# Wide two-tile PSUM accumulation for the MoBA and retention q/k projections, with early evacuation to SBUF and regrouped hi/lo matmuls

A Trainium2 kernel in Tile, reviewed for correctness before it was run.

## The reference

~~~python
import jax, jax.numpy as jnp
from jax import lax
import numpy as np
D_MODEL = 2048
BATCH = 1
SEQ = 256
DEPTH = 1
RET_HEADS = 4
RET_HEAD_DIM = 256
RET_WIDTH = RET_HEADS * RET_HEAD_DIM
RET_CHUNK = 128
RET_ROPE_THETA = 10000.0
MOBA_HEADS = 8
MOBA_HEAD_DIM = 128
MOBA_WIDTH = MOBA_HEADS * MOBA_HEAD_DIM
MOBA_BLOCK = 256
MOBA_TOPK = 3
MOBA_Q_CHUNK = 64
ROPE_THETA = 500000.0
ROT_DIM = MOBA_HEAD_DIM // 4
D_FF = 5632
CONV_WIDTH = 3
EPS = 1e-6
IN_SIZES = (RET_WIDTH, RET_WIDTH, RET_WIDTH, RET_WIDTH,
            MOBA_WIDTH, MOBA_WIDTH, MOBA_WIDTH,
            D_MODEL, D_MODEL)
IN_TOTAL = sum(IN_SIZES)
kernel_name = "hybrid_retention_moba_convffn"
def rmsnorm(x, w):
    xf = x.astype(jnp.float32)
    y = xf * lax.rsqrt(jnp.mean(xf * xf, axis=-1, keepdims=True) + EPS)
    return (y * w.astype(jnp.float32)).astype(x.dtype)
def rotary(x, rot_dim, theta):
    S = x.shape[1]
    pos = jnp.arange(S, dtype=jnp.float32)
    inv_freq = jnp.asarray(theta, jnp.float32) ** (-jnp.arange(0, rot_dim, 2, dtype=jnp.float32) / rot_dim)
    ang = pos[:, None] * inv_freq[None, :]
    cos = jnp.cos(ang)[None, :, None, :]
    sin = jnp.sin(ang)[None, :, None, :]
    xr = x[..., :rot_dim].astype(jnp.float32)
    x1, x2 = jnp.split(xr, 2, axis=-1)
    rot = jnp.concatenate([x1 * cos - x2 * sin, x2 * cos + x1 * sin], axis=-1).astype(x.dtype)
    return jnp.concatenate([rot, x[..., rot_dim:]], axis=-1)
def retention(q, k, v):
    B, S, H, dk = q.shape
    dv = v.shape[-1]
    C = RET_CHUNK
    N = S // C
    q = q.astype(jnp.float32)
    k = k.astype(jnp.float32) * (dk ** -0.5)
    v = v.astype(jnp.float32)
    log_g = jnp.log1p(-jnp.exp2(-5.0 - jnp.arange(H, dtype=jnp.float32)))
    i = jnp.arange(C, dtype=jnp.float32)
    diff = i[:, None] - i[None, :]
    causal = diff >= 0
    decay = jnp.where(causal[None], jnp.exp(log_g[:, None, None] * jnp.where(causal, diff, 0.0)[None]), 0.0)
    xi = jnp.exp(log_g[:, None] * (i[None, :] + 1.0))
    zeta = jnp.exp(log_g[:, None] * (C - 1.0 - i[None, :]))
    g_chunk = jnp.exp(log_g * C)
    def to_chunks(t):
        return t.reshape(B, N, C, H, t.shape[-1]).transpose(1, 0, 3, 2, 4)
    def step(state, xs):
        qc, kc, vc = xs
        scores = jnp.einsum('bhqd,bhkd->bhqk', qc, kc) * decay[None]
        inner = jnp.einsum('bhqk,bhkd->bhqd', scores, vc)
        cross = jnp.einsum('bhqd,bhde->bhqe', qc, state) * xi[None, :, :, None]
        new_state = state * g_chunk[None, :, None, None] + jnp.einsum(
            'bhkd,bhke->bhde', kc * zeta[None, :, :, None], vc)
        return new_state, inner + cross
    init = jnp.zeros((B, H, dk, dv), jnp.float32)
    _, out = lax.scan(step, init, (to_chunks(q), to_chunks(k), to_chunks(v)))
    return out.transpose(1, 0, 3, 2, 4).reshape(B, S, H, dv)
def moba_attention(q, k, v):
    B, S, H, d = q.shape
    dtype = q.dtype
    BS = MOBA_BLOCK
    Cq = MOBA_Q_CHUNK
    NB = -(-S // BS)
    S_pad = NB * BS
    NQ = S // Cq
    topk = min(MOBA_TOPK, NB)
    scale = d ** -0.5
    qh = q.transpose(0, 2, 1, 3)
    pad = ((0, 0), (0, 0), (0, S_pad - S), (0, 0))
    kb = jnp.pad(k.transpose(0, 2, 1, 3), pad).reshape(B, H, NB, BS, d)
    vb = jnp.pad(v.transpose(0, 2, 1, 3), pad).reshape(B, H, NB, BS, d)
    kmean = jnp.mean(kb.astype(jnp.float32), axis=3)
    q_all = qh.reshape(B, H, NQ, Cq, d).transpose(0, 2, 1, 3, 4).reshape(B * NQ, H, Cq, d)
    b_idx = jnp.repeat(jnp.arange(B, dtype=jnp.int32), NQ)
    n_idx = jnp.tile(jnp.arange(NQ, dtype=jnp.int32), B)
    hh = jnp.arange(H)[:, None, None]
    def step(args):
        qc, b, n = args
        kb_b, vb_b, km_b = kb[b], vb[b], kmean[b]
        q0 = n * Cq
        cb = q0 // BS
        qpos = q0 + jnp.arange(Cq)
        bscore = jnp.einsum('hqd,hnd->hqn', qc.astype(jnp.float32), km_b)
        past = jnp.arange(NB) < cb
        bscore = jnp.where(past[None, None, :], bscore, -jnp.inf)
        _, idx = lax.top_k(bscore, topk)
        valid = idx < cb
        k_sel = kb_b[hh, idx]
        v_sel = vb_b[hh, idx]
        s_sel = jnp.einsum('hqd,hqnkd->hqnk', qc, k_sel, preferred_element_type=jnp.float32) * scale
        s_sel = jnp.where(valid[..., None], s_sel, -jnp.inf).reshape(H, Cq, topk * BS)
        k_own = lax.dynamic_index_in_dim(kb_b, cb, axis=1, keepdims=False)
        v_own = lax.dynamic_index_in_dim(vb_b, cb, axis=1, keepdims=False)
        s_own = jnp.einsum('hqd,hkd->hqk', qc, k_own, preferred_element_type=jnp.float32) * scale
        kpos = cb * BS + jnp.arange(BS)
        s_own = jnp.where((kpos[None, :] <= qpos[:, None])[None], s_own, -jnp.inf)
        p = jax.nn.softmax(jnp.concatenate([s_sel, s_own], axis=-1), axis=-1).astype(dtype)
        p_sel = p[..., :topk * BS].reshape(H, Cq, topk, BS)
        p_own = p[..., topk * BS:]
        o = jnp.einsum('hqnk,hqnkd->hqd', p_sel, v_sel) + jnp.einsum('hqk,hkd->hqd', p_own, v_own)
        return o.astype(dtype)
    out = lax.map(step, (q_all, b_idx, n_idx))
    return out.reshape(B, NQ, H, Cq, d).transpose(0, 1, 3, 2, 4).reshape(B, S, H * d)
def causal_dwconv(u, w, b):
    S = u.shape[1]
    up = jnp.pad(u, ((0, 0), (CONV_WIDTH - 1, 0), (0, 0)))
    y = b
    for j in range(CONV_WIDTH):
        y = y + w[j] * up[:, j:j + S]
    return y
def setup_inputs(seed: int = 0) -> dict:
    key = jax.random.key(seed)
    ks = jax.random.split(key, 14)
    f32 = jnp.float32
    def normal(k, shape, scale):
        return jax.random.normal(k, shape, f32) * scale
    def gain(k, shape):
        return 1.0 + 0.05 * jax.random.normal(k, shape, f32)
    return {
        "x": jax.random.normal(ks[0], (BATCH, SEQ, D_MODEL), f32),
        "attn_norm_w": gain(ks[1], (DEPTH, D_MODEL)),
        "w_in": normal(ks[2], (DEPTH, D_MODEL, IN_TOTAL), D_MODEL ** -0.5),
        "ret_norm_w": gain(ks[3], (DEPTH, RET_WIDTH)),
        "w_ret_up": normal(ks[4], (DEPTH, RET_WIDTH, D_MODEL), RET_WIDTH ** -0.5),
        "w_moba_up": normal(ks[5], (DEPTH, MOBA_WIDTH, D_MODEL), MOBA_WIDTH ** -0.5),
        "w_out": normal(ks[6], (DEPTH, D_MODEL, D_MODEL), D_MODEL ** -0.5),
        "ffn_norm_w": gain(ks[7], (DEPTH, D_MODEL)),
        "w_ffn_up": normal(ks[8], (DEPTH, D_MODEL, 2 * D_FF), D_MODEL ** -0.5),
        "conv_w": normal(ks[9], (DEPTH, CONV_WIDTH, 2 * D_FF), CONV_WIDTH ** -0.5),
        "conv_b": normal(ks[10], (DEPTH, 2 * D_FF), 0.01),
        "w_ffn_down": normal(ks[11], (DEPTH, D_FF, D_MODEL), D_FF ** -0.5),
        "final_norm_w": gain(ks[12], (D_MODEL,)),
    }
def reference(x, attn_norm_w, w_in, ret_norm_w, w_ret_up, w_moba_up, w_out,
              ffn_norm_w, w_ffn_up, conv_w, conv_b, w_ffn_down, final_norm_w):
    B, S, _ = x.shape
    split_at = [int(s) for s in np.cumsum(IN_SIZES)[:-1]]
    for l in range(DEPTH):
        h = rmsnorm(x, attn_norm_w[l])
        proj = h @ w_in[l]
        rq, rk, rv, rg, mq, mk, mv, g_ret, g_moba = jnp.split(proj, split_at, axis=-1)
        rq = rotary(rq.reshape(B, S, RET_HEADS, RET_HEAD_DIM), RET_HEAD_DIM, RET_ROPE_THETA)
        rk = rotary(rk.reshape(B, S, RET_HEADS, RET_HEAD_DIM), RET_HEAD_DIM, RET_ROPE_THETA)
        rv = rv.reshape(B, S, RET_HEADS, RET_HEAD_DIM)
        o_ret = retention(rq, rk, rv)
        o_ret = o_ret * lax.rsqrt(jnp.mean(o_ret * o_ret, axis=-1, keepdims=True) + EPS)
        o_ret = o_ret.reshape(B, S, RET_WIDTH).astype(x.dtype) * ret_norm_w[l]
        o_ret = jax.nn.silu(rg) * o_ret
        mq = rotary(mq.reshape(B, S, MOBA_HEADS, MOBA_HEAD_DIM), ROT_DIM, ROPE_THETA)
        mk = rotary(mk.reshape(B, S, MOBA_HEADS, MOBA_HEAD_DIM), ROT_DIM, ROPE_THETA)
        mv = mv.reshape(B, S, MOBA_HEADS, MOBA_HEAD_DIM)
        o_moba = moba_attention(mq, mk, mv)
        merged = jax.nn.sigmoid(g_ret) * (o_ret @ w_ret_up[l]) + jax.nn.sigmoid(g_moba) * (o_moba @ w_moba_up[l])
        x = x + merged @ w_out[l]
        h2 = rmsnorm(x, ffn_norm_w[l])
        up = causal_dwconv(h2 @ w_ffn_up[l], conv_w[l], conv_b[l])
        a, b = jnp.split(up, 2, axis=-1)
        x = x + (jax.nn.silu(a) * b) @ w_ffn_down[l]
    return rmsnorm(x, final_norm_w)
_drawn_inputs = setup_inputs
def setup_inputs(seed=0):
    import zlib
    import numpy as np
    out = dict(_drawn_inputs(seed))
    spreads = {}
    factors = {'ret_norm_w': 3.491, 'conv_b': 8.0}
    for name, (base, spread) in spreads.items():
        noise = np.random.default_rng([zlib.crc32(name.encode()), seed]).standard_normal(out[name].shape)
        drawn = base * np.exp(spread * noise) if base else spread * noise
        out[name] = __import__('jax').numpy.asarray(drawn.astype(out[name].dtype))
    for name, factor in factors.items():
        out[name] = (out[name] * factor).astype(out[name].dtype)
    return out
~~~

## The kernel before

This version passed the check below.

~~~python
from contextlib import ExitStack
import numpy as np
import concourse.bass as bass
import concourse.tile as tile
from concourse import mybir
from concourse._compat import with_exitstack
F32 = mybir.dt.float32
F32R = mybir.dt.float32r
BF16 = mybir.dt.bfloat16
AF = mybir.ActivationFunctionType
OP = mybir.AluOpType
AX = mybir.AxisListType
PSUM = bass.MemoryType.PSUM
P = 128
S = 256
NT = S // P
D = 2048
KD = D // P
RH, RD = 4, 256
MH, MD = 8, 128
DFF = 5632
NFB = DFF // P
CW = 512
EPS = 1e-6
MASKED = -1e30
V_ATTN, V_RET, V_FFN, V_CONV = 0, 16, 24, 40
NVEC = V_CONV + 4 * 2 * NFB
RAW_BUFS, PART_BUFS = 4, 4
def pieces_in():
    rw, mw = RH * RD, MH * MD
    rq, rk, rv, rg = 0, rw, 2 * rw, 3 * rw
    mq = 4 * rw
    mk, mv = mq + mw, mq + 2 * mw
    gr = mq + 3 * mw
    gm = gr + D
    out = []
    for hg in range(2):
        out.append(("mv", hg, [(mv + CW * hg, CW)]))
        for hp in range(2):
            h = 4 * hg + 2 * hp
            out.append(("mqk", h, [(b + MD * x, MD) for x in (h, h + 1) for b in (mk, mq)]))
    for hg in range(2):
        out.append(("rv", hg, [(rv + CW * hg, CW)]))
        out.append(("rg", hg, [(rg + CW * hg, CW)]))
        for h in (2 * hg, 2 * hg + 1):
            out.append(("rqk", h, [(rk + RD * h, RD), (rq + RD * h, RD)]))
    gates = [(("gr", c, [(gr + CW * c, CW)]), ("gm", c, [(gm + CW * c, CW)])) for c in range(D // CW)]
    return out, gates
def plan():
    first, gates = pieces_in()
    groups = [(k, n, "w_in", cols, D) for k, n, cols in first]
    for c in range(D // CW):
        for k, n, cols in gates[c]:
            groups.append((k, n, "w_in", cols, D))
        groups.append(("um", c, "w_moba_up", [(CW * c, CW)], MH * MD))
        groups.append(("ur", c, "w_ret_up", [(CW * c, CW)], RH * RD))
    for c in range(D // CW):
        groups.append(("wo", c, "w_out", [(CW * c, CW)], D))
    for f in range(0, NFB, 2):
        cols = [(b + P * x, P) for x in (f, f + 1) for b in (0, DFF)]
        groups.append(("up", f, "w_ffn_up", cols, D))
    for c in range(D // CW):
        groups.append(("dn", c, "w_ffn_down", [(CW * c, CW)], DFF))
    return groups
@with_exitstack
def block(ctx: ExitStack, tc: tile.TileContext, a):
    nc = tc.nc
    groups = plan()
    sb = ctx.enter_context(tc.tile_pool(name="sb", bufs=1))
    wp = ctx.enter_context(tc.tile_pool(name="wp", bufs=1))
    ps = ctx.enter_context(tc.tile_pool(name="ps", bufs=1, space=PSUM))
    banks = ExitStack()
    spare = {"att": banks.enter_context(tc.tile_pool(name="psa", bufs=1, space=PSUM))}
    px = ctx.enter_context(tc.tile_pool(name="px", bufs=1))
    left, right = ExitStack(), ExitStack()
    ctx.enter_context(tc.manual_schedule())
    def pool(stack, name, side="left"):
        return stack.enter_context(tc.tile_pool(name=name, bufs=1, side=side))
    def f32(ap):
        return ap.bitcast(F32)
    raws, parts = {}, {}
    wts = a["wts"]
    n_halves = wts.shape[0]
    def spans(n):
        step = CW if n < 2 else 2 * CW
        return [slice(c, c + step) for c in range(0, 2 * CW, step)]
    def load(n, *some):
        if n < n_halves:
            if n not in raws:
                raws[n] = wp.tile([P, 2 * CW], F32, name="raw", bufs=RAW_BUFS)
            for w in some or spans(n):
                nc.sync.dma_start(raws[n][:, w], wts[n, :, w])
    def part(n, *some):
        if n < n_halves:
            if n not in parts:
                parts[n] = [wp.tile([P, 2 * CW], F32R, name=x, bufs=PART_BUFS) for x in ("whi", "wlo")]
            for w in some or spans(n):
                split2(parts[n][0][:, w], parts[n][1][:, w], raws[n][:, w])
            if not some or some[0] == spans(n)[-1]:
                raws.pop(n)
                load(n + RAW_BUFS)
    def split2(hi, lo, full, scale=None):
        if scale is None:
            nc.scalar.activation(hi, full, AF.Copy)
            nc.vector.tensor_sub(lo, full, f32(hi))
        else:
            nc.scalar.activation(hi, full, AF.Copy, scale=scale)
            nc.vector.scalar_tensor_tensor(lo, full, scale, f32(hi), op0=OP.mult, op1=OP.subtract)
    stream, between = [], []
    def mm(out, a, b, to=between, **kw):
        to.append(lambda: nc.tensor.matmul(out, a, b, **kw))
    def mm3(out, ah, al, bh, bl, start, stop, **kw):
        mm(out, ah, bh, start=start, stop=False, **kw)
        mm(out, ah, bl, start=False, stop=False, **kw)
        mm(out, al, bh, start=False, stop=stop, **kw)
    def flip(out, full):
        between.append(lambda: nc.tensor.transpose(out, full, ident))
    def issue():
        n, m = len(stream), len(between)
        first, done = n // 3, 0
        for i, one_mm in enumerate(stream):
            one_mm()
            while done < m and done * (n - first) < (i + 1 - first) * m:
                between[done]()
                done += 1
        assert done == m
        stream.clear()
        between.clear()
    def att(name):
        return spare["att"].tile([P, 512], F32, name=name, tag="att", bufs=4)
    def second_pair():
        if "up" not in spare:
            banks.close()
            spare.pop("att")
            spare["up"] = banks.enter_context(tc.tile_pool(name="psu", bufs=1, space=PSUM))
        return spare["up"].tile([P, 2, 512], F32, name="acc2", bufs=2)
    def pair(ap):
        return ap.rearrange("p (a t) -> p a t", a=2)
    def twice(ap):
        return ap[:, None, :].to_broadcast([ap.shape[0], 2, ap.shape[1]])
    def rsqrt(name, ss, n):
        nt = ss.shape[1]
        ms = sb.tile([P, nt], F32, name=name + "ms", bufs=2)
        nc.vector.tensor_scalar(ms, ss, 1.0 / n, EPS, op0=OP.mult, op1=OP.add)
        r = sb.tile([P, nt], F32, name=name, bufs=2)
        nc.gpsimd.tensor_tensor(r, ms, mhalf[:, :nt], op=OP.pow)
        return r
    def across(r):
        t = att("across")
        for j in range(NT):
            mm(t[:, j * P:(j + 1) * P], r[:, j:j + 1].to_broadcast([P, P]), ident, start=True, stop=True)
        return t[:, :S]
    tasks = []
    def spawn(task, *args, after=0):
        def stages():
            for _ in range(after):
                yield
            rest = task(*args)
            if rest is not None:
                yield from rest
        tasks.append(stages())
    def run_tasks():
        for g in list(tasks):
            try:
                next(g)
            except StopIteration:
                tasks.remove(g)
    vec = sb.tile([P, NVEC], F32, name="vec")
    nc.scalar.dma_start(vec[:, :V_RET], a["vec"][:, :V_RET])
    ident = sb.tile([P, P], F32, name="ident")
    one = sb.tile([P, 1], F32, name="one")
    nc.gpsimd.memset(one, 1.0)
    mhalf = sb.tile([P, NT], F32, name="mhalf")
    nc.gpsimd.memset(mhalf, -0.5)
    xb = px.tile([P, KD, 2, S], F32R, name="xb")
    xh, xl = xb[:, :, 0, :], xb[:, :, 1, :]
    ot = {k: px.tile([P, 8, S], F32R, name="ot" + k) for k in ("rh", "rl", "mh", "ml")}
    orows = a["out"].rearrange("(t p) d -> p t d", p=P)
    xrows = a["x"].rearrange("(t p) d -> p t d", p=P)
    p0 = pool(right, "p0", "right")
    p1 = pool(left, "p1")
    k1 = {}
    big = {}
    xts = {}
    def load_x(k):
        xts[k] = p0.tile([P, 2, S], F32, name="xt", bufs=RAW_BUFS)
        if k:
            nc.sync.dma_start(xts[k], a["xT"][:, k:k + 2, :])
            load(k // 2) if k < 2 * RAW_BUFS else None
        else:
            for j in range(2):
                nc.sync.dma_start(xts[0][:, j, :], a["xT"][:, j, :])
                load(0, spans(0)[j])
    def part_x(k):
        if k < KD:
            for j in range(2):
                split2(xh[:, k + j, :], xl[:, k + j, :], xts[k][:, j, :], vec[:, V_ATTN + k + j:V_ATTN + k + j + 1])
                if k == 0:
                    part(0, spans(0)[j])
        k -= 2
        if 0 <= k < KD:
            t = xts.pop(k)
            if k == 0:
                k1["sq"] = p0.tile([P, 2, S], F32, name="sq")
                nc.scalar.activation(k1["sq"], t, AF.Square)
            else:
                sq = p1.tile([P, 2, S], F32, name="sqk", tag="full", bufs=2)
                nc.scalar.activation(sq, t, AF.Square)
                nc.gpsimd.tensor_add(k1["sq"], k1["sq"], sq)
            if k + 2 * RAW_BUFS < KD:
                load_x(k + 2 * RAW_BUFS)
    def setup():
        yield
        cst = {}
        nc.sync.dma_start(ident, a["ident"])
        for name, p in (("mask", P), ("rcos", P), ("rsin", P), ("mcos", P), ("msin", 32)):
            cst[name] = p0.tile([p, a[name].shape[1]], F32, name=name)
            nc.sync.dma_start(cst[name], a[name])
        k1["decay"] = p1.tile([P, RH, S], F32, name="decay")
        nc.sync.dma_start(k1["decay"], a["decay"])
        nc.sync.dma_start(vec[:, V_RET:], a["vec"][:, V_RET:])
        yield
        yield
        yield
        for name, src in (("one", ident), ("mask", cst["mask"])):
            k1[name] = p1.tile([P, P], BF16, name=name + "b")
            nc.scalar.activation(k1[name], src, AF.Copy)
        ss = att("ss")
        for t in range(NT):
            for i in range(2):
                mm(ss[:, t:t + 1], k1["sq"][:, i, t * P:(t + 1) * P], one, start=i == 0, stop=i == 1)
        yield
        k1["r1"] = rsqrt("r1", ss[:, :NT], D)
        yield
        b = across(k1["r1"])
        yield
        for name, p in (("rcos", P), ("mcos", P), ("msin", 32)):
            k1[name] = p1.tile([p, S], F32, name=name + "r")
            nc.vector.tensor_mul(k1[name], cst[name], b[:p])
        k1["rsin"] = p1.tile([P, 2, S], F32, name="rsinr")
        nc.vector.scalar_tensor_tensor(k1["rsin"][:, 0, :], cst["rsin"], -1.0, b, op0=OP.mult, op1=OP.mult)
        nc.vector.tensor_mul(k1["rsin"][:, 1, :], cst["rsin"], b)
    def keep_v(acc, vh, vl):
        for t in range(NT):
            split2(vh[:, t, :], vl[:, t, :], acc[:, t, :], k1["r1"][:, t:t + 1])
    def keep_silu(acc, out):
        for t in range(NT):
            r = k1["r1"][:, t:t + 1]
            sig = p1.tile([P, CW], F32, name="sig", tag="tmp", bufs=2)
            nc.scalar.activation(sig, acc[:, t, :], AF.Sigmoid, scale=r)
            nc.vector.scalar_tensor_tensor(out[:, t, :], acc[:, t, :], r, sig, op0=OP.mult, op1=OP.mult)
    swap16 = [(i + 16) % 32 for i in range(32)]
    def moba(acc, h, vh, vl):
        hv = slice((h % 4) * MD, (h % 4 + 1) * MD)
        full = p1.tile([P, 2, S], F32, name="mfull", tag="full", bufs=2)
        nc.vector.tensor_mul(full, pair(acc), twice(k1["mcos"]))
        sw = p1.tile([32, 2, S], F32, name="sw", tag="tmp", bufs=2)
        nc.vector.stream_shuffle(sw, pair(acc[:32]), swap16)
        nc.gpsimd.tensor_mul(sw, sw, twice(k1["msin"]))
        nc.gpsimd.tensor_add(full[:32], full[:32], sw)
        yield
        kh = p1.tile([P, 2, S], F32R, name="mh", tag="kqh", bufs=4)
        kl = p1.tile([P, 2, S], F32R, name="ml", tag="kql", bufs=4)
        split2(kh, kl, full)
        yield
        s = att("s")
        mm3(s[:, :P], kh[:, 1, :P], kl[:, 1, :P], kh[:, 0, :P], kl[:, 0, :P], True, False)
        mm(s[:, :P], k1["one"], k1["mask"], start=False, stop=True)
        mm3(s[:, P:384], kh[:, 1, P:], kl[:, 1, P:], kh[:, 0, :], kl[:, 0, :], True, False)
        mm(s[:, S:384], k1["one"], k1["mask"], start=False, stop=True)
        yield
        st = p1.tile([P, 3, 2], F32, name="st", bufs=2)
        pe = p1.tile([P, 384], F32, name="pe", bufs=2)
        rows = (slice(0, P), slice(P, 384))
        for t, w in enumerate(rows):
            nc.vector.tensor_reduce(st[:, 0, t:t + 1], s[:, w], axis=AX.X, op=OP.max, negate=True)
        nc.vector.tensor_scalar_mul(st[:, 1, :], st[:, 0, :], MD ** -0.5)
        yield
        for t, w in enumerate(rows):
            nc.scalar.activation(pe[:, w], s[:, w], AF.Exp, scale=MD ** -0.5, bias=st[:, 1, t:t + 1],
                                 accum_out=st[:, 2, t:t + 1])
        ri = p1.tile([P, 2], F32, name="ri", bufs=2)
        nc.vector.reciprocal(ri, st[:, 2, :])
        for t, w in enumerate(rows):
            nc.vector.tensor_scalar_mul(pe[:, w], pe[:, w], ri[:, t:t + 1])
        yield
        pt = att("pt")
        for b in range(3):
            w = slice(b * P, (b + 1) * P)
            flip(pt[:, w], pe[:, w])
        yield
        th = p1.tile([P, 384], F32R, name="th", bufs=2)
        tl = p1.tile([P, 384], F32R, name="tl", bufs=2)
        split2(th, tl, pt[:, :384])
        yield
        o = att("o")
        mm3(o[:, :S], vh[:, 0, hv], vl[:, 0, hv], th[:, :S], tl[:, :S], True, False)
        mm3(o[:, P:S], vh[:, 1, hv], vl[:, 1, hv], th[:, S:], tl[:, S:], False, True)
        yield
        split2(ot["mh"][:, h, :], ot["ml"][:, h, :], o[:, :S])
    def retention(acc, h, vh, vl, gate):
        hv = slice((h % 2) * RD, (h % 2 + 1) * RD)
        fulls, hs, ls = [], [], []
        for x in range(2):
            full = p1.tile([P, 2, S], F32, name="rfull", tag="full", bufs=2)
            b = p1.tile([P, 2, S], F32, name="rb", tag="tmp", bufs=2)
            nc.vector.tensor_mul(full, pair(acc[:, x, :]), twice(k1["rcos"]))
            for i in range(2):
                nc.vector.tensor_mul(b[:, i, :], pair(acc[:, x, :])[:, 1 - i, :], k1["rsin"][:, i, :])
            nc.gpsimd.tensor_add(full, full, b)
            fulls.append(full)
        yield
        for full in fulls:
            hs.append(p1.tile([P, 2, S], F32R, name="rh", tag="kqh", bufs=4))
            ls.append(p1.tile([P, 2, S], F32R, name="rl", tag="kql", bufs=4))
            split2(hs[-1], ls[-1], full)
        yield
        s = att("rs")
        for i in range(2):
            mm3(s[:, :S], hs[0][:, i, :P], ls[0][:, i, :P], hs[1][:, i, :], ls[1][:, i, :], i == 0, i == 1)
        for i in range(2):
            mm3(s[:, S:384], hs[0][:, i, P:], ls[0][:, i, P:], hs[1][:, i, P:], ls[1][:, i, P:], i == 0, i == 1)
        yield
        full = p1.tile([P, 384], F32, name="sd", tag="pe", bufs=2)
        nc.vector.tensor_mul(full[:, :S], s[:, :S], k1["decay"][:, h, :])
        nc.vector.tensor_mul(full[:, S:], s[:, S:384], k1["decay"][:, h, :P])
        yield
        th = p1.tile([P, 384], F32R, name="rth", tag="th", bufs=2)
        tl = p1.tile([P, 384], F32R, name="rtl", tag="tl", bufs=2)
        split2(th, tl, full)
        yield
        o = att("ro")
        mm3(o[:, :RD], th[:, :P], tl[:, :P], vh[:, 0, hv], vl[:, 0, hv], True, True)
        mm3(o[:, RD:], th[:, P:S], tl[:, P:S], vh[:, 0, hv], vl[:, 0, hv], True, False)
        mm3(o[:, RD:], th[:, S:], tl[:, S:], vh[:, 1, hv], vl[:, 1, hv], False, True)
        yield
        ss = p1.tile([P, NT], F32, name="rss", bufs=2)
        on = p1.tile([P, NT, RD], F32, name="on", bufs=1)
        for t in range(NT):
            nc.scalar.activation(on[:, t, :], o[:, t * RD:(t + 1) * RD], AF.Square, accum_out=ss[:, t:t + 1])
        r = rsqrt("rr", ss, RD)
        yield
        for t in range(NT):
            nc.vector.scalar_tensor_tensor(on[:, t, :], o[:, t * RD:(t + 1) * RD], r[:, t:t + 1], gate[:, t, hv],
                                           op0=OP.mult, op1=OP.mult)
        yield
        tr = att("tr")
        for i in range(2):
            for t in range(NT):
                w = slice(i * P, (i + 1) * P)
                flip(tr[:, i * S + t * P:i * S + (t + 1) * P], on[:, t, w])
        yield
        for i in range(2):
            k = 2 * h + i
            split2(ot["rh"][:, k, :], ot["rl"][:, k, :], tr[:, i * S:(i + 1) * S], vec[:, V_RET + k:V_RET + k + 1])
    def flipped(full, dsth, dstl, k0, weight):
        trs = []
        for b in range(2):
            tr = att("ftr")
            for i in range(2):
                w = slice((2 * b + i) * P, (2 * b + i + 1) * P)
                for t in range(NT):
                    flip(tr[:, i * S + t * P:i * S + (t + 1) * P], full[:, t, w])
            trs.append(tr)
        yield
        for b in range(2):
            k = k0 + 2 * b
            if weight is None:
                split2(dsth[:, k:k + 2, :], dstl[:, k:k + 2, :], pair(trs[b]))
            else:
                for i in range(2):
                    split2(dsth[:, k + i, :], dstl[:, k + i, :], trs[b][:, i * S:(i + 1) * S],
                           vec[:, weight + k + i:weight + k + i + 1])
    def keep_sig(acc, out):
        for t in range(NT):
            nc.scalar.activation(out[:, t, :], acc[:, t, :], AF.Sigmoid, scale=k1["r1"][:, t:t + 1])
    def gate_moba(acc, sig):
        nc.vector.tensor_mul(sig, acc, sig)
    def merge(acc, sigr, sigm, c):
        nc.vector.tensor_mul(sigr, acc, sigr)
        nc.vector.tensor_add(sigr, sigr, sigm)
        yield
        yield from flipped(sigr, big["mh"], big["ml"], 4 * c, None)
    def residual(acc, xp, c):
        x2 = big["x2"][:, :, c * CW:(c + 1) * CW]
        nc.vector.tensor_add(x2, acc, xp)
        yield
        for t in range(NT):
            nc.scalar.activation(acc[:, t, :], x2[:, t, :], AF.Square, accum_out=big["ss2"][:, t, c:c + 1])
        yield from flipped(x2, xh, xl, 4 * c, V_FFN)
    def second_norm():
        ss = sb.tile([P, NT], F32, name="ss2t")
        nc.vector.reduce_sum(ss, big["ss2"], axis=AX.X)
        r = rsqrt("r2", ss, D)
        yield
        b = across(r)
        yield
        big["r2b"] = sb.tile([P, S], F32, name="r2b")
        nc.vector.tensor_copy(big["r2b"], b)
    def ffn_slot(f):
        if f < 8:
            return ot["rh"][:, f, :], ot["rl"][:, f, :]
        if f < 16:
            return ot["mh"][:, f - 8, :], ot["ml"][:, f - 8, :]
        return big["gh"][:, f - 16, :], big["gl"][:, f - 16, :]
    def ffn(acc, f):
        pf = big["pf"]
        u = big["u"][f % 2]
        y = pf.tile([P, 2, S], F32, name="y", bufs=2)
        if len(acc.shape) == 2:
            full = pair(acc)
        else:
            full = y
            nc.scalar.activation(y, acc[:, :, S:], AF.Copy)
            nc.vector.tensor_add(y, acc[:, :, :S], y)
        nc.vector.tensor_mul(u[:, :, 2:], full, twice(big["r2b"]))
        yield
        cv = [vec[:, V_CONV + 4 * (f + j * NFB):V_CONV + 4 * (f + j * NFB) + 4] for j in range(2)]
        for j in range(2):
            nc.scalar.activation(y[:, j, :], u[:, j, 0:S], AF.Identity, scale=cv[j][:, 0:1], bias=cv[j][:, 3:4])
        for i in (1, 2):
            for j in range(2):
                nc.vector.scalar_tensor_tensor(y[:, j, :], u[:, j, i:i + S], cv[j][:, i:i + 1], y[:, j, :],
                                               op0=OP.mult, op1=OP.add)
        yield
        g = pf.tile([P, S], F32, name="g", bufs=2)
        nc.scalar.activation(g, y[:, 0, :], AF.Silu)
        nc.vector.tensor_mul(g, g, y[:, 1, :])
        yield
        split2(*ffn_slot(f), g)
    def last(acc, c):
        w = slice(c * CW, (c + 1) * CW)
        x3 = big["x2"][:, :, w]
        nc.vector.tensor_add(x3, acc, x3)
        yield
        for t in range(NT):
            nc.scalar.activation(acc[:, t, :], x3[:, t, :], AF.Square, accum_out=big["ss3"][:, t, c:c + 1])
        nc.vector.tensor_mul(x3, x3, big["wf"][:, None, w].to_broadcast([P, NT, CW]))
    def finish(acc, t):
        c = D // CW - 1
        w = slice(c * CW, (c + 1) * CW)
        x3 = big["x2"][:, t, :]
        ss = sb.tile([P, 1], F32, name="ss3t", bufs=2)
        nc.vector.tensor_add(x3[:, w], acc, x3[:, w])
        nc.scalar.activation(acc, x3[:, w], AF.Square, accum_out=big["ss3"][:, t, c:c + 1])
        nc.vector.reduce_sum(ss, big["ss3"][:, t, :], axis=AX.X)
        r = rsqrt("r3", ss, D)
        nc.vector.tensor_mul(x3[:, w], x3[:, w], big["wf"][:, w])
        for c in range(D // CW):
            w = slice(c * CW, (c + 1) * CW)
            if c % 2:
                nc.scalar.activation(x3[:, w], x3[:, w], AF.Copy, scale=r)
                nc.scalar.dma_start(orows[:, t, w], x3[:, w])
            else:
                nc.vector.tensor_scalar_mul(x3[:, w], x3[:, w], r)
                nc.sync.dma_start(orows[:, t, w], x3[:, w])
    now = {}
    def opened(kind, n):
        if kind in ("mv", "rv"):
            now["v"] = [p1.tile([P, NT, CW], F32R, name="v" + x, bufs=2) for x in "hl"]
        elif kind == "rg":
            now["g"] = p1.tile([P, NT, CW], F32, name="gate", bufs=1)
        elif kind == "gr":
            if n == 0:
                right.close()
                big["pg"] = pool(right, "pg", "right")
            now["sr"] = big["pg"].tile([P, NT, CW], F32, name="sr", bufs=2)
        elif kind == "gm":
            now["sm"] = big["pg"].tile([P, NT, CW], F32, name="sm", bufs=1)
        elif kind == "um":
            return ot["mh"], ot["ml"]
        elif kind == "ur":
            if n == 0:
                assert len(tasks) <= 1, len(tasks)
                left.close()
                big["pm"] = pool(left, "pm")
                big["mh"], big["ml"] = (big["pm"].tile([P, KD, S], F32R, name="mg" + x) for x in "hl")
            return ot["rh"], ot["rl"]
        elif kind == "dn" and n == 0:
            big["wf"] = big["pf"].tile([P, D], F32, name="wf")
            nc.sync.dma_start(big["wf"], a["wf"][None, :].to_broadcast([P, D]))
        elif kind == "wo":
            now["xp"] = big["pm"].tile([P, NT, CW], F32, name="xp", bufs=2)
            nc.sync.dma_start(now["xp"], xrows[:, :, n * CW:(n + 1) * CW])
            return big["mh"], big["ml"]
        return xh, xl
    def closed(kind, n, acc, more):
        if kind in ("mv", "rv"):
            spawn(keep_v, acc, *now["v"], after=2 if slot == 4 else 0)
        elif kind == "rg":
            spawn(keep_silu, acc, now["g"])
        elif kind == "mqk":
            spawn(moba, acc[:, 0, :], n, *now["v"])
            spawn(moba, acc[:, 1, :], n + 1, *now["v"], after=2)
        elif kind == "rqk":
            spawn(retention, acc, n, *now["v"], now["g"])
        elif kind == "gr":
            spawn(keep_sig, acc, now["sr"])
        elif kind == "gm":
            spawn(keep_sig, acc, now["sm"])
        elif kind == "um":
            spawn(gate_moba, acc, now["sm"])
        elif kind == "ur":
            spawn(merge, acc, now["sr"], now["sm"], n)
        elif kind == "wo":
            if n == 0:
                assert not tasks, len(tasks)
                right.close()
                pr = pool(right, "pr", "right")
                big["x2"] = pr.tile([P, NT, D], F32, name="x2")
                for k in ("ss2", "ss3"):
                    big[k] = sb.tile([P, NT, 4], F32, name=k)
            spawn(residual, acc, now["xp"], n)
            if n == D // CW - 1:
                spawn(second_norm, after=1)
        elif kind == "up":
            if n == 0:
                assert not tasks, len(tasks)
                left.close()
                pf = big["pf"] = pool(left, "pf")
                big["gh"], big["gl"] = (pf.tile([P, NFB - 16, S], F32R, name="g" + x) for x in "hl")
                big["u"] = [pf.tile([P, 2, S + 2], F32, name=f"u{i}") for i in range(2)]
                for u in big["u"]:
                    nc.vector.memset(u[:, :, 0:2], 0.0)
            pairs = [acc[:, 0, :], acc[:, 1, :]] if more is None else [acc, more]
            spawn(ffn, pairs[0], n)
            spawn(ffn, pairs[1], n + 1, after=2)
        elif kind == "dn" and n < D // CW - 1:
            spawn(last, acc, n)
    idle = p1.tile([P, 2, S], F32, name="idle", tag="tmp", bufs=2)
    nc.vector.memset(idle[:, 0, :], 0.0)
    t = att("idle")
    for _ in range(5):
        nc.tensor.matmul(t[:, :S], idle[:, 0, :P], idle[:, 0, :], start=True, stop=True)
    for n in range(RAW_BUFS):
        load_x(2 * n)
    part_x(0)
    part_x(2)
    part(1)
    spawn(setup)
    def products(kind, act, accs, kc, halves, tokens, nk):
        for h, (hi, lo) in enumerate(halves):
            for j in range(2):
                kt = 4 * kc + 2 * h + j
                begin, end = kt == 0, kt == nk - 1
                xs = ffn_slot(kt) if kind == "dn" else [x[:, kt, :] for x in act]
                if len(accs) == 4:
                    for b in range(4):
                        w = slice(j * CW + b * P, j * CW + (b + 1) * P)
                        mm(accs[b], hi[:, w], xb[:, kt, :, :], start=begin, stop=False, to=stream)
                        mm(accs[b][:, :S], lo[:, w], xs[0], start=False, stop=end, to=stream)
                elif kind in ("mqk", "rqk", "up"):
                    for b in range(4):
                        w = slice(j * CW + b * P, j * CW + (b + 1) * P)
                        mm3(accs[b // 2][:, (b % 2) * S:(b % 2 + 1) * S], hi[:, w], lo[:, w], *xs,
                            begin and b % 2 == 0, end, skip_group_check=True, to=stream)
                else:
                    w = slice(j * CW, (j + 1) * CW)
                    for t in tokens:
                        tok = slice(t * P, (t + 1) * P)
                        mm3(accs[t], xs[0][:, tok], xs[1][:, tok], hi[:, w], lo[:, w], begin, end, to=stream)
    n_slots = n_halves // 2
    slot = 0
    for kind, n, _, _, rows in groups:
        nk = rows // P
        act = opened(kind, n)
        acc = ps.tile([P, 2, 512], F32, name="acc", bufs=2)
        accs = [acc[:, t, :] for t in range(NT)]
        more = None
        if kind == "up" and n >= 2:
            more = second_pair()
            accs += [more[:, t, :] for t in range(NT)]
        if (kind, n) == groups[-1][:2]:
            accs[1] = second_pair()[:, 0, :]
        for kc in range(nk // 4):
            for h in range(2):
                part_x(4 * slot + 4 + 2 * h)
                part(2 * slot + 2 + h)
            run_tasks()
            halves = [parts.pop(2 * slot + h) for h in range(2)]
            if slot < n_slots - 2:
                products(kind, act, accs, kc, halves, range(NT), nk)
                issue()
            elif slot == n_slots - 2:
                held = halves
            else:
                for t in range(NT):
                    products(kind, act, accs, kc - 1, held, [t], nk)
                    products(kind, act, accs, kc, halves, [t], nk)
                    issue()
                    finish(accs[t], t)
            slot += 1
        closed(kind, n, acc, more)
    assert not tasks and not between
    right.close()
    left.close()
    banks.close()
def stream(inputs):
    out = []
    for _, _, name, cols, rows in plan():
        w = inputs[name].reshape(rows, -1)
        w = np.concatenate([w[:, c:c + n] for c, n in cols], axis=1)
        out.append(w.reshape(rows // 256, 2, P, CW).transpose(0, 2, 1, 3).reshape(-1, P, 2 * CW))
    return np.concatenate(out, axis=0)
def constants():
    f = np.float32
    pos = np.arange(S, dtype=f)
    def angles(rot, theta):
        inv = f(theta) ** (-np.arange(0, rot, 2, dtype=f) / f(rot))
        ang = (pos[:, None] * inv[None, :]).astype(f).T
        return np.cos(ang).astype(f), np.sin(ang).astype(f)
    rcos, rsin = angles(RD, 10000.0)
    c, s = angles(MD // 4, 500000.0)
    mcos = np.concatenate([c, c, np.ones((MD - 32, S), f)])
    msin = np.concatenate([-s, s])
    lg = np.log1p(-np.exp2(f(-5) - np.arange(RH, dtype=f))).astype(f)
    diff = pos[None, :] - pos[:P, None]
    dec = np.where(diff >= 0, np.exp(lg[:, None, None] * np.maximum(diff, 0)[None]), 0).astype(f) * f(RD ** -0.5)
    decay = dec.transpose(1, 0, 2)
    i = np.arange(P)
    mask = np.where(i[None, :] <= i[:, None], f(0), f(MASKED))
    return {"rcos": rcos, "rsin": rsin, "mcos": mcos, "msin": msin, "decay": decay,
            "ident": np.eye(P, dtype=f), "mask": mask}
def kernel(**inputs):
    import concourse.bacc as bacc
    from concourse.bass_utils import run_bass_kernel_spmd
    arr = {k: np.asarray(v) for k, v in inputs.items()}
    x = arr["x"].reshape(S, D)
    def columns(v):
        return v.reshape(-1, P).T
    conv = np.concatenate([arr["conv_w"].reshape(3, -1), arr["conv_b"].reshape(1, -1)])
    conv = conv.reshape(4, 2 * NFB, P).transpose(2, 1, 0).reshape(P, -1)
    ins = {
        "wts": stream(arr),
        "x": x,
        "xT": x.T.reshape(KD, P, S).transpose(1, 0, 2),
        "vec": np.concatenate([columns(arr["attn_norm_w"]), columns(arr["ret_norm_w"]), columns(arr["ffn_norm_w"]),
                               conv], axis=1),
        "wf": arr["final_norm_w"],
        **constants(),
    }
    nc = bacc.Bacc("TRN2", target_bir_lowering=False, num_devices=1)
    arrays, aps = {}, {}
    for name, v in ins.items():
        v = np.ascontiguousarray(v)
        arrays[f"in_{name}"] = v
        aps[name] = nc.dram_tensor(f"in_{name}", v.shape, mybir.dt.from_np(v.dtype), kind="ExternalInput").ap()
    aps["out"] = nc.dram_tensor("out_0", (S, D), F32, kind="ExternalOutput").ap()
    with tile.TileContext(nc) as tc:
        block(tc, aps)
    r = run_bass_kernel_spmd(nc, [arrays], core_ids=[0])
    return r.results[0]["out_0"].reshape(1, S, D)
~~~

## The change

The q/k projections adopt the scheme that the FFN up-projection already uses. Each 128-column weight block streams against `xh` and `xl` together as 512 moving columns, plus one 256-column pass for the low weights, which replaces three 256-column matmuls. A group then fills two `acc` tiles, so a helper `summed` adds the two halves into SBUF as soon as the group closes, and the rotary code works in place on that copy. The matmuls are also regrouped so that high-weight products run together and low-weight products follow. For q/k groups, blocks 0 and 1 go before blocks 2 and 3, which delays the need for the second tile.

~~~diff
--- before.py
+++ after.py
@@ -249,14 +249,21 @@
             sig = p1.tile([P, CW], F32, name="sig", tag="tmp", bufs=2)
             nc.scalar.activation(sig, acc[:, t, :], AF.Sigmoid, scale=r)
             nc.vector.scalar_tensor_tensor(out[:, t, :], acc[:, t, :], r, sig, op0=OP.mult, op1=OP.mult)
     swap16 = [(i + 16) % 32 for i in range(32)]
-    def moba(acc, h, vh, vl):
+    def summed(acc, name):
+        full = p1.tile([P, 2, S], F32, name=name, tag="full", bufs=2)
+        if len(acc.shape) == 2:
+            nc.scalar.activation(full, pair(acc), AF.Copy)
+        else:
+            nc.scalar.activation(full, acc[:, :, S:], AF.Copy)
+            nc.vector.tensor_add(full, acc[:, :, :S], full)
+        return full
+    def moba(full, h, vh, vl):
         hv = slice((h % 4) * MD, (h % 4 + 1) * MD)
-        full = p1.tile([P, 2, S], F32, name="mfull", tag="full", bufs=2)
-        nc.vector.tensor_mul(full, pair(acc), twice(k1["mcos"]))
         sw = p1.tile([32, 2, S], F32, name="sw", tag="tmp", bufs=2)
-        nc.vector.stream_shuffle(sw, pair(acc[:32]), swap16)
+        nc.vector.stream_shuffle(sw, full[:32], swap16)
+        nc.vector.tensor_mul(full, full, twice(k1["mcos"]))
         nc.gpsimd.tensor_mul(sw, sw, twice(k1["msin"]))
         nc.gpsimd.tensor_add(full[:32], full[:32], sw)
         yield
         kh = p1.tile([P, 2, S], F32R, name="mh", tag="kqh", bufs=4)
@@ -297,19 +304,17 @@
         mm3(o[:, :S], vh[:, 0, hv], vl[:, 0, hv], th[:, :S], tl[:, :S], True, False)
         mm3(o[:, P:S], vh[:, 1, hv], vl[:, 1, hv], th[:, S:], tl[:, S:], False, True)
         yield
         split2(ot["mh"][:, h, :], ot["ml"][:, h, :], o[:, :S])
-    def retention(acc, h, vh, vl, gate):
+    def retention(fulls, h, vh, vl, gate):
         hv = slice((h % 2) * RD, (h % 2 + 1) * RD)
-        fulls, hs, ls = [], [], []
-        for x in range(2):
-            full = p1.tile([P, 2, S], F32, name="rfull", tag="full", bufs=2)
+        hs, ls = [], []
+        for full in fulls:
             b = p1.tile([P, 2, S], F32, name="rb", tag="tmp", bufs=2)
-            nc.vector.tensor_mul(full, pair(acc[:, x, :]), twice(k1["rcos"]))
             for i in range(2):
-                nc.vector.tensor_mul(b[:, i, :], pair(acc[:, x, :])[:, 1 - i, :], k1["rsin"][:, i, :])
+                nc.vector.tensor_mul(b[:, i, :], full[:, 1 - i, :], k1["rsin"][:, i, :])
+            nc.vector.tensor_mul(full, full, twice(k1["rcos"]))
             nc.gpsimd.tensor_add(full, full, b)
-            fulls.append(full)
         yield
         for full in fulls:
             hs.append(p1.tile([P, 2, S], F32R, name="rh", tag="kqh", bufs=4))
             ls.append(p1.tile([P, 2, S], F32R, name="rl", tag="kql", bufs=4))
@@ -489,12 +494,14 @@
             spawn(keep_v, acc, *now["v"], after=2 if slot == 4 else 0)
         elif kind == "rg":
             spawn(keep_silu, acc, now["g"])
         elif kind == "mqk":
-            spawn(moba, acc[:, 0, :], n, *now["v"])
-            spawn(moba, acc[:, 1, :], n + 1, *now["v"], after=2)
+            pairs = [acc[:, 0, :], acc[:, 1, :]] if more is None else [acc, more]
+            heads = [summed(p, "mfull") for p in pairs]
+            spawn(moba, heads[0], n, *now["v"])
+            spawn(moba, heads[1], n + 1, *now["v"], after=2)
         elif kind == "rqk":
-            spawn(retention, acc, n, *now["v"], now["g"])
+            spawn(retention, [summed(t, "rfull") for t in (acc, more)], n, *now["v"], now["g"])
         elif kind == "gr":
             spawn(keep_sig, acc, now["sr"])
         elif kind == "gm":
             spawn(keep_sig, acc, now["sm"])
@@ -537,20 +544,30 @@
     part_x(0)
     part_x(2)
     part(1)
     spawn(setup)
+    def wide_products(accs, k0, halves, nk, blocks):
+        tiles = [(k0 + 2 * h + j, hl, b, slice(j * CW + b * P, j * CW + (b + 1) * P))
+                 for h, hl in enumerate(halves) for j in range(2) for b in blocks]
+        for kt, (hi, _), b, w in tiles:
+            mm(accs[b], hi[:, w], xb[:, kt, :, :], start=kt == 0, stop=False, to=stream)
+        for kt, (_, lo), b, w in tiles:
+            mm(accs[b][:, :S], lo[:, w], xb[:, kt, 0, :], start=False, stop=kt == nk - 1, to=stream)
     def products(kind, act, accs, kc, halves, tokens, nk):
+        if len(accs) == 4:
+            if kind == "up":
+                for h in range(2):
+                    wide_products(accs, 4 * kc + 2 * h, halves[h:h + 1], nk, range(4))
+            else:
+                for blocks in ((0, 1), (2, 3)):
+                    wide_products(accs, 4 * kc, halves, nk, blocks)
+            return
         for h, (hi, lo) in enumerate(halves):
             for j in range(2):
                 kt = 4 * kc + 2 * h + j
                 begin, end = kt == 0, kt == nk - 1
                 xs = ffn_slot(kt) if kind == "dn" else [x[:, kt, :] for x in act]
-                if len(accs) == 4:
-                    for b in range(4):
-                        w = slice(j * CW + b * P, j * CW + (b + 1) * P)
-                        mm(accs[b], hi[:, w], xb[:, kt, :, :], start=begin, stop=False, to=stream)
-                        mm(accs[b][:, :S], lo[:, w], xs[0], start=False, stop=end, to=stream)
-                elif kind in ("mqk", "rqk", "up"):
+                if kind in ("mqk", "rqk", "up"):
                     for b in range(4):
                         w = slice(j * CW + b * P, j * CW + (b + 1) * P)
                         mm3(accs[b // 2][:, (b % 2) * S:(b % 2 + 1) * S], hi[:, w], lo[:, w], *xs,
                             begin and b % 2 == 0, end, skip_group_check=True, to=stream)
@@ -568,8 +585,11 @@
         accs = [acc[:, t, :] for t in range(NT)]
         more = None
         if kind == "up" and n >= 2:
             more = second_pair()
+        elif kind == "rqk" or kind == "mqk" and n >= 2:
+            more = ps.tile([P, 2, 512], F32, name="acc", bufs=2)
+        if more is not None:
             accs += [more[:, t, :] for t in range(NT)]
         if (kind, n) == groups[-1][:2]:
             accs[1] = second_pair()[:, 0, :]
         for kc in range(nk // 4):
~~~

## The check

The check is the build for the chip, then a run in the instruction-level simulator with its race detector on. The run must end, and the outputs must be finite and agree with the reference within bounds. The ways it can end:

A. it passes
B. a data race: two accesses to the same memory (SBUF, PSUM or DRAM) that nothing orders, a PSUM bank conflict among them
C. a semaphore race: a wait that different increments can meet, or an increment or clear that is not ordered with a wait and can change what the wait sees
D. deadlock or hang: instructions wait on each other for ever, whether the build finds the cycle, the simulator stops, or the run times out
E. NaN or inf turns up in an output or on the way
F. wrong values: finite, but they differ from the reference by more than the check allows
G. a read of memory that was never written or still holds another tile's data, or an access out of bounds
H. the build refuses the kernel: no space, an operand or instruction that the hardware rules do not allow, or a check of the builder such as low-precision accumulation
I. the chip stops the program with an error

## The review, before the run

**PSUM slots of `acc` (greatest risk).** The tag has two slots, and a wide group now takes both. As the tiles here are released in order, each tile's first write has to follow the last use of the tile two before it.
- `mv0` is written in slots 0–3. `keep_v` has `after=2` and reads it in slot 6.
- `mqk0` stays narrow in slots 4–7, and `summed` reads it inside `closed`. `mqk2` first writes in slot 8, when both slots are free.
- `mv1` (12–15) takes a slot that `summed` emptied after slot 11. `keep_v` reads it in `run_tasks` of slot 16. The second tile of `mqk4` is first written later in slot 16, in blocks (2, 3).
- `mqk6` (20–23) follows a group emptied at close. `rv0` is read at slot 28.
- `rg0` is read by `keep_silu` at slot 32, before the second tile of `rqk0` is written in that slot. `rv1`, `rg1` and `rqk2` repeat this at 44 and 48.
- `gr0` at slot 56 finds both slots empty.

No tile waits on a reader that comes later in the code. The matmuls in `between` wait on ACT, DVE and GpSimd work that comes earlier in the code, which waits on older PE work. No cycle appears.

**The tag of `more`.** It uses `name="acc", bufs=2` in `ps`, as `acc` does. PSUM stays at four `acc` banks plus four `att` banks.

**The `full` tag, two slots (second risk).** `summed` now fills both slots at close, so they live longer.
- For `mqk0`, head 0 reaches `split2(kh, kl, full)` in slot 9. Head 1, with `after=2`, reaches it in slot 11, and `mqk2` closes after that.
- For `mqk4`, head 1 splits in slot 23, and `mqk6` closes after slot 23.
- Retention splits two slots after its close and reallocates four slots after it.
- The last `sqk` user of the tag is in slot 3, since `part_x` stops at `k - 2 = 14`.

**Layout.** The mqk blocks are k, q of head h, then k, q of head h+1, so `[acc, more]` are the two heads. The rqk blocks are two k halves then two q halves, so `(acc, more)` gives `hs[0]` = k and `hs[1]` = q as before.

**Accumulation.** Each `accs[b]` is one bank with one group. The Trainium skill's PSUM page says a first matmul clears written bits over the whole bank for the quadrants it writes. Here the only `start` is the 512-column product at `kt == 0`, and it precedes every `lo` product. All 512 columns are written. `stop` falls only on the last `lo` product over `[:, :S]`, exactly as in the wide up path that already passed. `wide_products` gives `kt = k0 + 2*h + j`; with `halves[h:h+1]` and `4*kc + 2*h` the up path covers the same indices.

**In-place rotary.** `stream_shuffle(sw, full[:32], swap16)` precedes the multiply that overwrites `full`. In retention, both `b` products read `full` before `tensor_mul(full, full, ...)`. The signs in `rsin` and `msin` are unchanged. `mcos` is ready in slot 7, and the first MoBA stage runs in slot 8.

**Engine rules.** `tensor_add(full, acc[:, :, :S], full)` has one PSUM input, within the VectorE limit on that same page. The ACT and DVE reads of one bank are ordered through `full`. All operands start at partition 0.

**Weights.** `parts` for a slot are used twice within it and freed before the slot after next needs them. Four buffers suffice.

**Numerics.** The three products are the same and only the summation order differs.

**Task lengths.** The yields in `moba` and `retention` are unchanged, so the asserts on `tasks` and the pool closings hold.

The place that deserves least trust is the second tile's first write in slots 16, 32 and 48, where the release happens in the same slot. The `run_tasks()` call before `products` closes it.

Chances: A 93%, B 1%, C 0.5%, D 2.5%, E 0.3%, F 1%, G 0.5%, H 1%, I 0.2%.

Forecast: A

## The result

The version passed the check. It also gave the right result on a Trainium2 chip.

## An earlier try

An earlier version of this change deadlocked:

~~~text
DeadlockException: Deadlock detected!
Tile whi_679 (needed by I-681, InstActivation from kernel.py::104) is waiting for a slot of tag 'whi' (without tag= or offset=, a tile's tag is its name) of pool 'wp' (bufs=4); all of that tag's slots are held by whi_558, whi_564, whi_629, whi_635.
Tile acc_628 (needed by I-663, InstMatmult from kernel.py::111) is waiting for a slot of tag 'acc' (without tag= or offset=, a tile's tag is its name) of pool 'ps' (bufs=2); all of that tag's slots are held by acc_357, acc_627.
Tile raw_683 (needed by I-684, InstDMACopy from kernel.py::92) is waiting for a slot of tag 'raw' (without tag= or offset=, a tile's tag is its name) of pool 'wp' (bufs=4); all of that tag's slots are held by raw_562, raw_568, raw_633, raw_639.
If the tiles on a line above must be live at the same time, raise bufs= for their tag or give some of them another tag.
  line 670, in kernel: with tile.TileContext(nc) as tc:
~~~

From that version to this one:

~~~diff
--- before.py
+++ after.py
@@ -252,19 +252,17 @@
     swap16 = [(i + 16) % 32 for i in range(32)]
     def summed(acc, name):
         full = p1.tile([P, 2, S], F32, name=name, tag="full", bufs=2)
-        nc.scalar.activation(full, acc[:, :, S:], AF.Copy)
-        nc.vector.tensor_add(full, acc[:, :, :S], full)
+        if len(acc.shape) == 2:
+            nc.scalar.activation(full, pair(acc), AF.Copy)
+        else:
+            nc.scalar.activation(full, acc[:, :, S:], AF.Copy)
+            nc.vector.tensor_add(full, acc[:, :, :S], full)
         return full
-    def moba(acc, h, vh, vl):
+    def moba(full, h, vh, vl):
         hv = slice((h % 4) * MD, (h % 4 + 1) * MD)
         sw = p1.tile([32, 2, S], F32, name="sw", tag="tmp", bufs=2)
-        if len(acc.shape) == 2:
-            full = p1.tile([P, 2, S], F32, name="mfull", tag="full", bufs=2)
-            kq = pair(acc)
-        else:
-            full = kq = acc
-        nc.vector.stream_shuffle(sw, kq[:32], swap16)
-        nc.vector.tensor_mul(full, kq, twice(k1["mcos"]))
+        nc.vector.stream_shuffle(sw, full[:32], swap16)
+        nc.vector.tensor_mul(full, full, twice(k1["mcos"]))
         nc.gpsimd.tensor_mul(sw, sw, twice(k1["msin"]))
         nc.gpsimd.tensor_add(full[:32], full[:32], sw)
         yield
@@ -497,7 +495,8 @@
         elif kind == "rg":
             spawn(keep_silu, acc, now["g"])
         elif kind == "mqk":
-            heads = [acc[:, 0, :], acc[:, 1, :]] if more is None else [summed(t, "mfull") for t in (acc, more)]
+            pairs = [acc[:, 0, :], acc[:, 1, :]] if more is None else [acc, more]
+            heads = [summed(p, "mfull") for p in pairs]
             spawn(moba, heads[0], n, *now["v"])
             spawn(moba, heads[1], n + 1, *now["v"], after=2)
         elif kind == "rqk":
~~~

## Which parts matter

Each of these was run through the same check:

- the change without its part at lines 541 to 542 (from `def products(kind, act, accs, kc, halves, tokens, nk):`) of the kernel before: was refused by the build ("  line 654, in kernel: with tile.TileContext(nc) as tc:")
- the change without its part at lines 547 to 552 (from `if len(accs) == 4:`) of the kernel before: passed the check

## Why

The risk sits in the `acc` tag of pool `ps`. It has two slots, and a wide group takes both through `more = ps.tile([P, 2, 512], F32, name="acc", bufs=2)`. The last reader of every earlier `acc` tile must therefore not wait on the matmuls into the new group's second tile; placing it in code before the first of them is the plain way.

The earlier try fixes where this is tight. With four slots per group, `mv` 0 is slots 0–3, `mqk` 0 is 4–7 and `mqk` 2 is 8–11. `mqk` 2 is the first group to take two tiles. In the earlier try `mqk` 0 handed `acc[:, 1, :]` straight to `moba` with `after=2`. That task idles in slots 8 and 9 and first reads the bank in slot 10.

The waiter comes earlier in code: the slot 8 matmuls of blocks (2, 3) into `more`. By then `mv` 0's slot has gone to `mqk` 2's first tile, and the other is still held by `mqk` 0. The message agrees: `acc_628` waits while `acc_357` and `acc_627` hold the tag. The numbers 627 and 628 are consecutive, as `acc` and `more` are when created.

The DVE read in slot 10 stands behind the `part` work of slot 9. That work needs a `whi` slot, which slot 8's blocked matmuls would free. The `whi` and `raw` lines of the message are this backlog. Slot 10's `part` work also precedes that read, so by the count of slots alone, SBUF space apart, fewer than eight slots in `whi` and `wlo` would only move the block (not run).

The version under review closes this with `heads = [summed(p, "mfull") for p in pairs]`. It runs in `closed`, at the end of slot 7, for the narrow group too. The tile's last reader is then the ACT copy in `nc.scalar.activation(full, pair(acc), AF.Copy)`, emitted before any slot 8 matmul.

At slots 16, 32 and 48 the second tile needs the PSUM slot of `mv` 1, `rg` 0 or `rg` 1. `keep_v` or `keep_silu` reads that tile in the same slot's `run_tasks()`, which precedes `products`. The block order (0, 1), (2, 3) only delays the need; by code order the release precedes the waiter without it (not run).

The copies moved the pressure to the tag `full`, also two slots. `mqk` head 1 is split in the fourth slot after its group closes, and the next `summed` comes at the end of that slot. An `after` of 3 there would put the last reader behind the next allocation (not run).

The numbers hold because `stream_shuffle(sw, full[:32], swap16)` and both `b` products precede the in-place multiply of `full`. Reversed, they would rotate values already scaled by cosine (not run). `summed` copies one half with ACT before the add, so the add has one PSUM input. The Trainium skill's PSUM page says a VectorE instruction given two reads the second as zeros.

Within a bank, the 512-column product with `start=kt == 0` is issued first, and only the last `lo` product carries `stop`.

Of the two runs with a part left out, one decides little and the other shows a dependency. Keeping the old `if len(accs) == 4:` branch passed because the new early return makes it unreachable. Leaving out `wide_products` and its call was refused by the build; the printed line gives no reason. By the code, the remaining path writes only `accs[b // 2]`, so `more` would be read unwritten.

The evidence does not settle what the regrouping gains in speed.

## On a chip

The result states that this version also gave the right values on a Trainium2 chip, so the run made gives no sign that ACT, DVE and PE met on a PSUM bank, though right values alone do not prove that they stayed apart. Why that matters rests on the PSUM page of the Trainium skill, which says the hardware raises an error on such a collision instead of arbitrating. Speed, and behaviour over many runs, rest on nothing shown.

## The review in hindsight

The forecast was right. The step that decided it is "`mqk0` stays narrow in slots 4–7, and `summed` reads it inside `closed`. `mqk2` first writes in slot 8, when both slots are free." That is the very point on which the earlier try deadlocked, and the review closed it with the line that repairs it.

The review named slots 16, 32 and 48 as the place deserving least trust. For the printed version that holds, since there the release comes in the same slot as the need, while at slot 8 it comes before. Slot 8 is the first trip that needs both tiles, and it follows the one q/k group that stays narrow. Its release depends on `summed` also covering the two-dimensional case, which is the less obvious branch. The review counted the slot without naming that branch.

The `full` tag was rightly put second, with the split and close slots counted out.

## What to carry to other kernels

When a group of work starts taking every slot of a PSUM tag, find the last reader of each earlier tile of that tag and check that it comes in code before the first write of the new group's last tile. Start with the first trip that goes wide, and include the groups that keep the old narrow shape, since a delayed reader there can deadlock the build. In a deadlock message with several tags, look for the wait whose release is emitted later in code; the other lines may be its backlog. If the remedy is to copy out early, count the slots of the tag that receives the copy as well.
